# A change to a kernel

A Trainium2 kernel in raw Bass. Each change is traced through the code before it is run; then its result is given, and at the end why.

## The inputs

From the reference program:

~~~python
D_MODEL = 1024
BATCH = 1
SEQ = 1024
DEPTH = 1
DEC_BATCH = 8
DEC_SEQ = 4
PAST_LEN = 4096
PAGE_SIZE = 128
HEAD_DIM = 64
ATT_HEADS = 8
ATT_KV_HEADS = 2
ATT_REP = ATT_HEADS // ATT_KV_HEADS
CMP_BLOCK = 32
CMP_STRIDE = 16
CMP_HIDDEN = 64
SEL_BLOCK = 64
SEL_TOPN = 16
WINDOW = 512
SEL_Q_BLOCK = 64
WIN_Q_BLOCK = 128
N_BUCKETS = 32
MAX_DISTANCE = 128
SSD_HEADS = 8
SSD_HEAD_DIM = 64
SSD_GROUPS = 2
SSD_REP = SSD_HEADS // SSD_GROUPS
SSD_STATE = 64
SSD_CONV = 4
SSD_CHUNK = 128
D_ATT = ATT_HEADS * HEAD_DIM
D_SSD = SSD_HEADS * SSD_HEAD_DIM
D_MIX = D_ATT + D_SSD
D_KV = ATT_KV_HEADS * HEAD_DIM
D_CONV = D_SSD + 2 * SSD_GROUPS * SSD_STATE
D_FF = ((8 * D_MODEL // 3 + 255) // 256) * 256
OFF_KV = D_ATT
OFF_GATE = OFF_KV + 6 * D_KV
OFF_Z = OFF_GATE + 3 * ATT_HEADS
OFF_XBC = OFF_Z + D_SSD
OFF_DT = OFF_XBC + D_CONV
D_IN = OFF_DT + SSD_HEADS
RMS_EPS = 1e-6
SEL_FORCE = 1e30
kernel_name = 'hymba_nsa_ssd_step'
~~~

The reference program's inputs, by name, type and shape:

~~~text
x_prompt: float32 [1, 1024, 1024]
x_sample: float32 [8, 4, 1024]
cache_k_cmp: float32 [1, 320, 128, 2, 64]
cache_v_cmp: float32 [1, 320, 128, 2, 64]
cache_k_sel: float32 [1, 320, 128, 2, 64]
cache_v_sel: float32 [1, 320, 128, 2, 64]
cache_k_win: float32 [1, 8, 512, 2, 64]
cache_v_win: float32 [1, 8, 512, 2, 64]
state_conv: float32 [1, 8, 3, 768]
state_ssm: float32 [1, 8, 8, 64, 64]
page_table: int32 [8, 32]
norm_mix: float32 [1, 1024]
w_in: float32 [1, 1024, 2592]
q_norm: float32 [1, 64]
k_norm: float32 [1, 64]
cmp_pe: float32 [1, 2, 32, 64]
cmp_w1: float32 [1, 2, 32, 64, 64]
cmp_w2: float32 [1, 2, 64, 64]
rel_bias: float32 [32, 8]
conv_w: float32 [1, 4, 768]
conv_b: float32 [1, 768]
dt_bias: float32 [1, 8]
a_log: float32 [1, 8]
d_skip: float32 [1, 8]
ssd_norm: float32 [1, 512]
w_out: float32 [1, 1024, 1024]
norm_ffn: float32 [1, 1024]
w_gate: float32 [1, 1024, 2816]
w_up: float32 [1, 1024, 2816]
w_down: float32 [1, 2816, 1024]
~~~

## The kernel

This version passes the check below. Parts that the changes do not touch are left out, as marked.

~~~python
import math
from collections import deque, namedtuple
from contextlib import ExitStack, contextmanager
import numpy as np
import concourse.bass as bass
from concourse import mybir
from concourse.alu_op_type import AluOpType as ALU
ACT = mybir.ActivationFunctionType
AX = mybir.AxisListType
F32 = mybir.dt.float32
U32 = mybir.dt.uint32
I32 = mybir.dt.int32
P = 128
DM, SEQ, DB, DS, PAST, PAGE = 1024, 1024, 8, 4, 4096, 128
HD, NH, NG, REP = 64, 8, 2, 4
CSTRIDE, CHID, SELB, TOPN, WIN = 16, 64, 64, 15, 512
# ... lines 17 to 27 left out
NT = SEQ // P
# ... lines 29 to 33 left out
BIASW = 384
# ... lines 35 to 38 left out
def _shape_constants():
# ... lines 40 to 42 left out
    parts = {
# ... lines 44 to 60 left out
    at, out = 0, []
# ... lines 62 to 90 left out
def stage(nc, names):
    with ExitStack() as ctx:
# ... lines 93 to 102 left out
        with nc.Block() as block:
            @block.sync
            def _(sp):
                nums.sort()
                first = 0
                for i in range(1, len(nums) + 1):
                    if i == len(nums) or nums[i] != nums[i - 1] + 1:
                        sp.sem_clear(range(nums[first], nums[i - 1] + 1))
                        first = i
# ... lines 112 to 120 left out
BCOPIES = 16
T_ORDER = (1, 3, 5, 7, 6, 4, 2, 0)
Q_PAIRS = [(t, g) for t in T_ORDER for g in range(NG)]
W_RING, X_RING, EV_RING, RAW_RING = 3, 3, 3, 3
PIECE = TOK // 3
CONV, ROWS, ZGATE, NORM, SMALL = "conv", "rows", "z", "norm", "small"
# ... lines 127 to 134 left out
def double_queries(sp, m, n, rp, half=0):
# ... lines 136 to 139 left out
def stage_project(nc, io, m):
# ... lines 141 to 144 left out
    kind = [x[0] for x in blocks]
# ... lines 146 to 148 left out
    by_act = [kind[b] == CONV for b, p in items]
# ... lines 150 to 164 left out
    TA, TB, SUMS, SIDE = m.bank[4], m.bank[5], m.bank[6], m.bank[7]
# ... lines 166 to 174 left out
    m.bias = early("bias", [P, NH, 256])
# ... lines 176 to 183 left out
    x = b_("x_tile", [P, X_RING, DM])
    ut_0 = b_("u_whole", [P, KT, P])
    w1 = Region(nc, m.kd_start, m.kd_end)("cmp_w1_twice", [P, 2, CSTRIDE, 2, CHID])
    z_ = Region(nc, m.z_start, m.z_end)
# ... lines 188 to 193 stand in the diff
    gain_rows = z_("gain_rows", [KT + 2, P])
    warm = z_("warm", [P, 1])
    junk = z_("junk", [P, DM], mybir.dt.bfloat16)
    N_CMP = SEQ // CSTRIDE
    pe_rows = z_("cmp_pe_rows", [2 * CSTRIDE, 2, P])
    pe_T = z_("cmp_pe_T", [P, 2, 2 * CSTRIDE])
    w2 = z_("cmp_w2_early", [CHID, 2, HD])
    up = z_("second_half", [CHID, 2, NG, N_CMP + 2])
    hid = z_("hidden", [CHID, 2, NG, N_CMP])
    sqc = z_("kc_square", [N_CMP, DKV])
    ut_1 = z_("u_whole_odd", [P, KT, P])
# ... lines 205 to 210 left out
    first = Region(nc, m.qT_start, m.qT_start + 2 * SEQ * 4)
    raw_first = first("w_in_first", [P, RAW_RING, 4, P])
    kc = first("kc_tok", [N_CMP, DKV])
    low_kc = first("kc_low", [P, NG, N_CMP])
# ... lines 215 to 229 left out
    FIRST_WIN = (SEQ - WIN) // P
# ... lines 231 to 234 left out
    with stage(nc, "x_loaded*3 raw_landed*3 first_landed*3 w_first w_hi w_ready x_root x_scaled x_turned u_whole u_hi u_ready projected taken_a "
# ... lines 236 to 247 left out
        def taken(engine, i):
            engine.wait_ge(s.taken_a if by_act[i] else s.taken_v, taken_before[i])
# ... lines 250 to 259 left out
        def load_parameters(sp):
            for dst, src, sem in (
# ... lines 262 to 268 left out
                sp.dma_start(dst, src, allow_slow_non_contiguous=True).then_inc(sem, 16)
        N_PARAMS = 10
        with nc.Block() as block:
            @block.sync
            def _(sp):
# ... lines 274 to 287 left out
                def store_back(b, i):
# ... lines 289 to 301 left out
                    if which in (4, 5):
# ... lines 303 to 305 left out
                        dst = out_tiles(prompt_out[which])[:, lo - FIRST_WIN:hi - FIRST_WIN, :]
                    else:
                        dst = out_tiles(prompt_out[which])[:, lo:hi, :]
                    sp.dma_start(dst, src[:, lo:hi, :] if which in (3, 5) else stage_rows[:, 0:hi - lo, :]).then_inc(sem, 16)
                def window_caches():
                    flat = lambda o: o.rearrange("o b t g d -> (o b) t (g d)")
                    for dst, old in ((io.s_k_win, io.cache_k_win), (io.s_v_win, io.cache_v_win)):
                        sp.dma_start(flat(dst)[:, 0:WIN - DS, :], flat(old)[:, DS:WIN, :]).then_inc(s.kept, 16)
# ... lines 314 to 335 left out
                for b in range(W_RING, len(blocks)):
                    load_w(b, 0)
                    load_w(b, 1)
                    if 3 <= b < 7:
# ... lines 340 to 347 stand in the diff
                        sp.dma_start(io.s_conv.rearrange("o b k c -> (o b k) c"), tail_rows[0:24, :]).then_inc(s.tail_stored, 16)
                        window_caches()
                    done = b - 4
# ... lines 351 to 354 left out
                    if done in slot_of and kind[done] in (ROWS, NORM):
                        for i in range(3):
                            store_back(done, i)
# ... lines 358 to 368 stand in the diff
                    double_queries(sp, m, q, 0).then_inc(m.q_first, 16)
                    double_queries(sp, m, q, 0, 1).then_inc(m.q_first, 16)
                flat = lambda o: o.rearrange("o b t g d -> (o b) t (g d)")
                for dst, new in ((io.s_k_win, io.kw_new), (io.s_v_win, io.vw_new)):
                    sp.dma_start(flat(dst)[:, WIN - DS:WIN, :], new.rearrange("(b t) c -> b t c", b=DB)).then_inc(s.kept, 16)
                sp.wait_ge(s.tail_stored, 32)
                sp.wait_ge(s.kept, 16 * 4)
                sp.wait_ge(s.bias_loaded, 16 * (P // BCOPIES))
            @block.tensor
            def _(pe):
# ... lines 379 to 431 left out
                def compress(kv):
                    if kv == 0:
                        pe.wait_ge(s.w1_loaded, 16 * 8)
                        pe.wait_ge(s.tail_taken, 2)
                        pe.wait_ge(s.bias_row, 1)
# ... lines 437 to 454 left out
                def turn_kc():
                    pe.wait_ge(s.kc_normed, 1)
                    nc.tensor.transpose(SIDE[:, 0:N_CMP], kc[:, :], c("ident")[0:N_CMP, 0:N_CMP]).then_inc(s.kc_turned, 1)
# ... lines 458 to 467 left out
                nc.tensor.transpose(SUMS[:, 0:KT + 2], gain_rows[:, :], c("ident")[0:KT + 2, 0:KT + 2]).then_inc(s.gains_turned, 1)
# ... lines 469 to 518 left out
            def _(act):
                chain = Chain(act, s.act_c)
                def statistics(j):
# ... lines 522 to 524 left out
                    nc.scalar.activation(x_rstd[0:r, j:j + 1], ss[0:r, at:at + 1], ACT.Sqrt, scale=1.0 / DM,
                                         bias=c("eps")[0:r, :]).then_inc(s.x_root, 1)
                def u_hi(j):
                    for h in range(2):
                        act.wait_ge(s.u_whole, 2 * j + h + 1)
                        nc.scalar.activation(u[:, HI, 4 * h:4 * h + 4, j * P:j * P + rows[j]],
                                             ut_of(j)[:, 4 * h:4 * h + 4, 0:rows[j]], ACT.Copy).then_inc(s.u_hi, 1)
                def w_hi(b, half):
# ... lines 533 to 538 left out
                    nc.scalar.activation(wp[:, b % W_RING, HI, 4 * half:4 * half + 4, 0:width],
                                         raw_of(q)[:, :, 0:width], ACT.Copy).then_inc(s.w_hi, 1)
                def take_conv(i):
# ... lines 542 to 547 left out
                    if p < 2:
                        nc.scalar.activation(ev[:, slot_of[b], lo:lo + PIECE], bank[:, 0:PIECE], ACT.Copy).then_inc(s.taken_a, 1)
                        return
                    nc.scalar.activation(ev[:, slot_of[b], lo:lo + PROMPT_END], bank[:, 0:PROMPT_END], ACT.Copy)
                    nc.scalar.activation(raws[:, b, :, 3:3 + DS], bank[:, PROMPT_END:PIECE].rearrange(
                        "p (b t) -> p b t", b=DB), ACT.Copy).then_inc(s.taken_a, 1)
# ... lines 554 to 558 left out
                    nc.scalar.activation(m.xc[:, b, 0:SEQ], ev[:, slot_of[b], 0:SEQ], ACT.Identity,
                                         bias=m.convb[:, b:b + 1], scale=m.convw[:, 0, b:b + 1])
                    nc.scalar.activation(m.xc[:, b, SEQ:TOK].rearrange("p (b t) -> p b t", b=DB), raws[:, b, :, 0:DS],
                                         ACT.Identity, bias=m.convb[:, b:b + 1],
                                         scale=m.convw[:, 0, b:b + 1]).then_inc(s.tapped, 1)
# ... lines 564 to 568 left out
                def hide(kv):
                    act.wait_ge(s.added, kv + 1)
                    nc.scalar.activation(hid[:, kv, :, 0:N_CMP - 1], up[:, kv, :, 0:N_CMP - 1], ACT.Silu,
                                         bias=m.cmp_pre[:, kv:kv + 1]).then_inc(s.hidden_done, 1)
                def softplus():
                    act.wait_ge(s.low_ready, 1)
                    for rows_, tiles in dt_parts:
                        chain(nc.scalar.activation(t2[rows_, tiles, :], t1[rows_, tiles, :], ACT.Exp))
                    nc.scalar.activation(m.alog[:, :], m.alog[:, :], ACT.Exp).then_inc(s.head_decay, 1)
                    for rows_, tiles in dt_parts:
                        nc.scalar.activation(t2[rows_, tiles, :], t2[rows_, tiles, :], ACT.Ln,
                                             bias=c("one")[rows_, :]).then_inc(s.log_ready, 1)
# ... lines 581 to 584 left out
                        act.wait_ge(s.summed, x_ - 1)
                    nc.scalar.activation(sq[:, x_ % 2, :], m.bank[i % 4][:, 0:PIECE], ACT.Square).then_inc(s.squared, 1)
                def keys_hi(b):
                    br, src = blocks[b][1] // 2 - 1, ev[:, slot_of[b], 3:3 + SEQ]
# ... lines 589 to 597 stand in the diff
                    if x_ >= 2:
                        taken(act, norms[x_ - 2])
                    nc.scalar.activation(rs[:, x_ % 2, :], SUMS[:, 0:PIECE], ACT.Sqrt, scale=1.0 / HD, bias=c("eps")).then_inc(s.rooted, 1)
                def copy_back(b, i):
                    k = n_back[b, i]
                    lo, hi = back_groups[i]
                    bank, which = (TA, TB)[k % 2], blocks[b][1]
                    act.wait_ge(s.turned_back, k + 1)
                    t, r = hi - lo, rows[lo]
                    src = bank[0:r, 0:t * P].rearrange("p (t c) -> p t c", t=t)
                    if kind[b] == ZGATE:
                        act.wait_ge(s.bias_stored, 16)
                        act.wait_ge(s.page_row, 1)
                        act.wait_ge(s.kc_stats, 1)
                        y = nc.scalar.activation(m.z[0:r, lo:hi, which * P:(which + 1) * P], src, ACT.Silu)
                    elif kind[b] == SMALL:
                        src = bank[0:r, 0:t * 32].rearrange("p (t c) -> p t c", t=t)
                        nc.scalar.activation(m.gates[0:r, lo:hi, :], src[:, :, 0:3 * NH], ACT.Sigmoid)
                        y = nc.scalar.activation(m.dt[0:r, lo:hi, 0:8], src[:, :, 3 * NH:32], ACT.Copy)
                    elif which in (3, 5):
                        act.wait_ge(s.tail_turned, 2)
                        y = nc.scalar.activation(m.v[0:r, lo:hi, 0 if which == 3 else 1, :], src, ACT.Copy)
                    else:
# ... lines 621 to 624 left out
                        y = nc.scalar.activation(kout[0:r, q % 2, 0:t * P], bank[0:r, 0:t * P], ACT.Copy)
                    y.then_inc(s.copied_back, 1)
                act.dma_start(m.consts[:, 0:P + 1], io.consts[:, 0:P + 1]).then_inc(s.consts_in, 16)
                for dst, src in ((gain_rows[0:KT, :], io.norm_mix.rearrange("o (c p) -> (o c) p", p=P)),
                                 *[(gain_rows[KT + i:KT + i + 1, h * HD:(h + 1) * HD], g) for i, g in
                                   enumerate((io.q_norm, io.k_norm)) for h in range(2)]):
                    act.dma_start(dst, src).then_inc(s.gains_in, 16)
# ... lines 632 to 652 left out
                for i, (b, p) in enumerate(items):
# ... lines 654 to 664 left out
                    if b == FIRST_NORM and p == 0:
                        nc.scalar.activation(st[:, 2:4], st[:, 0:2], ACT.Sqrt, scale=1.0 / HD,
                                             bias=c("eps")[0:N_CMP, :]).then_inc(s.kc_root, 1)
# ... lines 668 to 688 left out
            def _(pool):
                def w_lo(b):
                    width = sum(y[1] for y in blocks[b][2])
                    for half in range(2):
# ... lines 693 to 697 left out
                        nc.gpsimd.tensor_tensor(low, raw_of(q)[:, :, 0:width],
                                                wp[:, b % W_RING, HI, 4 * half:4 * half + 4, 0:width].bitcast(F32),
                                                ALU.subtract).then_inc(s.w_ready, 1)
# ... lines 701 to 717 left out
            def _(dve):
# ... lines 719 to 734 left out
                def u_lo(j):
                    r = slice(j * P, j * P + rows[j])
                    for h in range(2):
                        dve.wait_ge(s.u_hi, 2 * j + h + 1)
                        nc.vector.tensor_tensor(u[:, LO, 4 * h:4 * h + 4, r], ut_of(j)[:, 4 * h:4 * h + 4, 0:rows[j]],
                                                u[:, HI, 4 * h:4 * h + 4, r].bitcast(F32), ALU.subtract).then_inc(s.u_ready, 1)
                def w_lo_first(half):
                    dve.wait_ge(s.w_hi, half + 1)
                    nc.vector.tensor_tensor(wp[:, 0, LO, 4 * half:4 * half + 4, :], raw_of(half),
                                            wp[:, 0, HI, 4 * half:4 * half + 4, :].bitcast(F32),
                                            ALU.subtract).then_inc(s.w_first, 1)
# ... lines 746 to 759 left out
                def take(i):
# ... lines 761 to 763 left out
                    if p == 0:
# ... lines 765 to 768 left out
                        else:
                            old = b - EV_RING
                            dve.wait_ge(s.conv_done, 2 * (old + 1))
                            dve.wait_ge(s.tail_kept, old + 1)
# ... lines 773 to 789 left out
                def take_compressed(kv):
# ... lines 791 to 797 left out
                    nc.vector.tensor_reduce(st[:, 0:2], sqc[:, :].rearrange("p (g d) -> p g d", g=NG), AX.X,
                                            ALU.add).then_inc(s.taken_cmp, 1)
                def norm_kc():
                    dve.wait_ge(s.kc_root, 1)
                    dve.wait_ge(m.params_in, 16 * N_PARAMS)
                    chain(nc.vector.reciprocal(st[:, 2:4], st[:, 2:4]))
                    k3 = kc[:, :].rearrange("p (g d) -> p g d", g=NG)
                    chain(nc.vector.tensor_tensor(k3, k3, st[:, 2:4].unsqueeze(2).broadcast_to([N_CMP, NG, HD]), ALU.mult))
                    nc.vector.tensor_tensor(k3, k3, m.kn[0:N_CMP, :].unsqueeze(1).broadcast_to([N_CMP, NG, HD]),
# ... lines 807 to 824 stand in the diff
                    for rows_, tiles in dt_parts:
                        n_, r = tiles.stop - tiles.start, rows_.stop
                        x_, low = m.dt[rows_, tiles, 0:8], t1[rows_, tiles, :]
                        chain(nc.vector.tensor_tensor(x_, x_, m.dtb[rows_, :].unsqueeze(1).broadcast_to([r, n_, 8]), ALU.add))
# ... lines 829 to 842 left out
                def normed(i):
# ... lines 844 to 868 left out
                    if p == 2:
                        dve.wait_ge(s.taken_v, taken_before[i])
                        dst = m.ksTs if which == 2 else m.kwTs
                        nc.vector.tensor_copy(dst[:, :], ev[:, slot_of[b], 3 + SEQ:3 + TOK]).then_inc(s.keys_done, 1)
# ... lines 873 to 887 left out
                for j in range(3, n):
                    scale_x(j)
                    make_u(j)
                    u_lo(j)
                    if j == 5:
# ... lines 893 to 899 stand in the diff
                nc.vector.tensor_copy(pe_T[:, :, :], SIDE[:, 320:384].rearrange("p (k t) -> p k t", k=2))
                chain(nc.vector.tensor_scalar(m.rowf[:, :], SIDE[:, 256:256 + 2 * DB], 8.0, c("p_mod"), ALU.mult, ALU.add))
                nc.vector.tensor_copy(m.rows[:, :], m.rowf[:, :]).then_inc(s.page_row, 1)
                for i, (b, p) in enumerate(items):
                    if kind[b] == CONV and p == 2:
                        taps(b)
                    if i == last_item[6] + 1:
                        for h, (lo, hi) in enumerate(((0, 4), (4, 6))):
                            dve.wait_ge(s.tail_turned, h + 1)
                            nc.vector.tensor_copy(tail_rows[:, lo * P:hi * P], SIDE[0:27, 0:(hi - lo) * P]
# ... lines 910 to 937 left out
    sb = Region(nc, m.work_end, m.mix_start)
# ... lines 939 to 944 left out
def stage_ssd(nc, io, m):
    c = m.c
    sb = Region(nc, m.qT_start, m.work_end)
# ... lines 948 to 961 left out
    sums = sb("dta_sums", [P, 3, NT, 8])
# ... lines 963 to 973 left out
    XT, SIDE, SEG0, TURN, Y, YO, ST = 0, 1, 2, 4, 5, 6, 7
# ... lines 975 to 988 left out
    with stage(nc, "padded zeroed db_ready sums_ready sums_taken ex_ready s0_turned s0_taken cm_ready cpad_ready diag_ready bm_ready "
# ... lines 990 to 992 left out
        with nc.Block() as block:
# ... lines 994 to 1106 left out
            def _(act):
# ... lines 1108 to 1117 left out
                def square(i):
                    act.wait_ge(s.gated, i + 1)
                    for g in range(NG):
                        x = nc.scalar.activation(junk[0:rows[i], :], out(i)[:, 256 * g:256 * (g + 1)], ACT.Square,
                                                 accum_out=ysum[0:rows[i], 0, i, g:g + 1])
                        chain(x)
                def roots(a, b):
                    chain(nc.scalar.activation(ysum[:, 1, a:b, :], ysum[:, 0, a:b, :], ACT.Ln, scale=1.0 / 256,
                                               bias=c("eps")))
# ... lines 1127 to 1150 left out
            def _(pool):
# ... lines 1152 to 1158 left out
                def to_end(i):
# ... lines 1160 to 1163 left out
                    dst = xes[:, :] if i == 0 else xe[:, i % 2, :]
# ... lines 1165 to 1185 left out
            def _(dve):
                chain = Chain(dve, s.dve_c)
                def prologue():
# ... lines 1189 to 1204 left out
                    nc.vector.tensor_tensor(sums_s[:, DIFF, :], sums_s[:, TOT, :], sums_s[:, AC, :],
                                            ALU.subtract).then_inc(s.sums_taken, 1)
# ... lines 1207 to 1230 left out
                def front(i):
# ... lines 1232 to 1242 left out
                    nc.vector.tensor_copy(bt[0:r, i % 2, :], m.bank[SIDE][0:r, 0:P]).then_inc(s.bt_ready, 1)
# ... lines 1244 to 1310 left out
def stage_prompt_attention(nc, io, m):
    c = m.c
    assert SEQ // SELB <= 16
    sb = Region(nc, m.prompt_att_start, m.work_end)
    BEHIND, RING_P = 2, 3
    psel = sb("p_sel", [P, RING_P, 2, SEQ])
    pwc = sb("p_win_cmp", [P, RING_P, 2, 704])
    SLOTS_P = 8
    pt = sb("p_T", [P, 4, 2, 2, P])
# ... lines 1320 to 1325 stand in the diff
    CMP, SEL, WINB = 0, 1, 2
    CC = 640
    units = [(t, g, rp) for t, g in pairs for rp in range(2)]
    win_tiles = lambda t: min(t, 4) + 1
    cmp_keys = lambda t: 8 * t + 7
    keys_of = lambda t, branch: (t + 1) * P if branch == 0 else win_tiles(t) * P
    def pt_slot(F):
        x = F % SLOTS_P
# ... lines 1334 to 1336 left out
    def tiles(u):
        t = units[u][0]
        return ([(SEL, k, k * P, P) for k in range(t + 1)] +
                [(WINB, t + 1 - win_tiles(t) + k, k * P, P) for k in range(win_tiles(t))] + [(CMP, 0, CC, cmp_keys(t))])
    def fills(u):
        x = tiles(u)
        return [x[i:i + 2] for i in range(0, len(x), 2)]
    first_fill = [0]
# ... lines 1345 to 1351 stand in the diff
        return range(n * i // 4, n * (i + 1) // 4)
    def halves(n):
        return [(a, min(a + 512, n)) for a in range(0, n, 512)]
    def cmp_at(n):
        return 1024 * (n % 2) + 704
    def near(n, keys):
        at, a = 1024 * (n % 2), max(0, keys - 256)
        return slice(at + a, at + keys), slice(256 - keys + a, 256)
    weighed_at, turned_at, pending = {}, {}, deque()
    for u in range(U + BEHIND):
        for i in range(4):
            for f in share(u - BEHIND, i) if u >= BEHIND else ():
                pending.append((u - BEHIND, f))
# ... lines 1365 to 1370 left out
    def head(u, r):
        t, g, rp = units[u]
        return g * REP + 2 * rp + r
    w = place_compression(nc, m)
    with stage(nc, "gates_out gates_in tables cmp_loaded q_second q_loaded*2 q_split scored prepared exp_done rated scaled turned copied_v copied_a weighted o_taken dve_c pool_c") as s:
        def copied(engine, F):
            engine.wait_ge(s.copied_a if by_act[F] else s.copied_v, copies_before[F])
        with nc.Block() as block:
            @block.sync
            def _(sp):
# ... lines 1381 to 1386 left out
                def gates_by_row():
                    sp.wait_ge(s.gates_out, 16)
                    for b in range(DB):
                        for g in range(NG):
                            src = bass.AP(io.gate_dram.tensor, b * DS * 3 * NH + g * 3 * REP, [[3 * NH, DS], [3, REP], [1, 3]])
                            p0 = (b % B4) * 32 + g * 16
                            sp.dma_start(m.gate_rows[p0:p0 + 16, b // B4, :], src).then_inc(s.gates_in, 16)
                def sample_bias_tables(p0):
                    for q in range(DS):
                        sp.dma_start(m.srow[p0 + q * REP:p0 + (q + 1) * REP, :],
                                     bass.AP(m.bias_dram.tensor, (p0 // 16) % NG * REP * BCOPIES * BIASW + 127 - q,
                                             [[BCOPIES * BIASW, REP], [1, 132]])).then_inc(s.tables, 16)
# ... lines 1399 to 1402 left out
                for n, (t, g) in list(enumerate(pairs))[Q_RAW:]:
# ... lines 1404 to 1408 left out
                    if n == 7:
# ... lines 1410 to 1412 left out
                        sp.dma_start(m.ssdn, bass.AP(io.ssd_norm.tensor, 0, [[0, P], [1, DSSD]])).then_inc(m.ssm_loaded, 16)
# ... lines 1414 to 1422 left out
            def _(pe):
                def scores(u, i):
                    t, g, rp = units[u]
                    n, branch = 4 * u + i, i // 2
# ... lines 1427 to 1429 left out
                    keys = keys_of(t, branch)
                    lo = (t + 1) * P - keys
                    parts = [(m.bank[2 * (n % 2) + h][:, 0:b - a], m.kd[:, branch, g, lo + a:lo + b])
# ... lines 1433 to 1439 left out
                    mm.then_inc(s.scored, 1)
                def turn(v, f):
                    t, g, rp = units[v]
                    F = first_fill[v] + f
                    if F >= 3:
                        copied(pe, F - 3)
                    for k, (br, _, col, width) in enumerate(fills(v)[f]):
                        pe.wait_ge(s.scaled, 2 * v + (1 if br == SEL else 2))
# ... lines 1448 to 1452 left out
                def weigh(v, f):
                    t, g, rp = units[v]
                    F = first_fill[v] + f
# ... lines 1456 to 1477 left out
            def copy(engine, v, f):
                F = first_fill[v] + f
                engine.wait_ge(s.turned, F + 1)
                if F >= SLOTS_P:
                    engine.wait_ge(s.weighted, F - SLOTS_P + 1)
                widths = [x[3] for x in fills(v)[f]]
                dst, src = pt_slot(F), m.bank[4 + F % 3][:, :].rearrange("p (k r q) -> p k r q", k=2, r=2)
                whole = sum(1 for x in widths if x == P)
                parts = [(dst[:, 0:whole, :, :], src[:, 0:whole, :, :])] if whole else []
                if whole < len(widths):
                    parts.append((dst[0:widths[-1], whole, :, :], src[0:widths[-1], whole, :, :]))
                for to, have in parts:
                    x = nc.scalar.activation(to, have, ACT.Copy) if by_act[F] else nc.vector.tensor_copy(to, have)
                x.then_inc(s.copied_a if by_act[F] else s.copied_v, 1)
            def region(n, keys):
                return m.psum[:, 1024 * (n % 2):1024 * (n % 2) + keys]
            @block.scalar
            def _(act):
                def exps(u, i):
                    t, g, rp = units[u]
                    n, branch, r = 4 * u + i, i // 2, i % 2
                    act.wait_ge(s.prepared, n + 1)
                    if u >= RING_P:
# ... lines 1501 to 1511 stand in the diff
                    for i in range(4):
                        if u >= BEHIND:
                            for f in share(u - BEHIND, i):
                                if by_act[first_fill[u - BEHIND] + f]:
# ... lines 1516 to 1519 left out
            def _(pool):
                chain = Chain(pool, s.pool_c)
                def split_queries(u):
                    n, rp = divmod(u, 2)
# ... lines 1524 to 1529 left out
                    if u >= Q_UNITS:
                        pool.wait_ge(s.scored, 4 * (u - Q_UNITS + 1))
                    raw, part = qd[:, n % Q_RAW, 2 * rp:2 * rp + 2, :], qs[:, u % Q_UNITS, :, :, :]
                    chain(nc.gpsimd.tensor_copy(part[:, HI, :, :], raw))
                    nc.gpsimd.tensor_tensor(part[:, LO, :, :], raw, part[:, HI, :, :].bitcast(F32),
                                            ALU.subtract).then_inc(s.q_split, 1)
                for u in range(3):
                    split_queries(u)
                for u in range(U):
                    if u + 3 < U:
                        split_queries(u + 3)
                    t, g, rp = units[u]
                    gate = lambda r, br: m.gates[:, t, 3 * head(u, r) + br:3 * head(u, r) + br + 1]
                    pool.wait_ge(s.rated, 2 * u + 1)
                    for r in range(2):
                        p = psel[:, u % RING_P, r, 0:(t + 1) * P]
                        x = nc.gpsimd.tensor_scalar(p, p, scale[:, u, r, SEL:SEL + 1], gate(r, SEL), ALU.mult, ALU.mult)
                    x.then_inc(s.scaled, 1)
                    pool.wait_ge(s.rated, 2 * u + 2)
                    for r in range(2):
                        for br, p in ((WINB, pwc[:, u % RING_P, r, 0:win_tiles(t) * P]), (CMP, pwc[:, u % RING_P, r, CC:CC + cmp_keys(t)])):
                            x = nc.gpsimd.tensor_scalar(p, p, scale[:, u, r, br:br + 1], gate(r, br), ALU.mult, ALU.mult)
                    x.then_inc(s.scaled, 1)
# ... lines 1553 to 1590 stand in the diff
                    sc = scale[:, u, :, brs]
                    chain(nc.vector.tensor_scalar(sc, sums[:, u, :, brs], 1e-30, None, ALU.max))
                    nc.vector.reciprocal(sc, sc).then_inc(s.rated, 1)
                def take_o(v):
                    t, g, rp = units[v]
                    dve.wait_ge(s.weighted, burst_end[v])
                    k = 2 * g + rp
# ... lines 1598 to 1619 left out
SLOTS = 8
HW_ = CSTRIDE * DKV // 2
def sample_order():
    comp = lambda u, qs=range(8): [("comp", u, q) for q in qs]
    keys = lambda hb, js=range(8): [("keys", hb, j, b) for j in js for b in range(B4)]
# ... lines 1625 to 1663 left out
def sample_attention(nc, io, m, w):
    c = m.c
    order, chunks = sample_order(), sample_chunks()
    at = {fill: f for f, fill in enumerate(order)}
# ... lines 1668 to 1673 left out
    def by_act(f):
        kind = order[f][0]
# ... lines 1676 to 1682 left out
    with stage(nc, "turned copied_v copied_a used grouped win_k_in win_v_in shifted added hidden_done projected "
# ... lines 1684 to 1695 left out
        with nc.Block() as block:
            @block.sync
            def _(sp):
# ... lines 1699 to 1706 left out
                def store(hb):
                    sp.wait_ge(s.o_ready, hb + 1)
                    for b in range(B4):
                        t0 = (hb * B4 + b) * DS
                        dst = io.o_dram[t0:t0 + DS, :].rearrange("t (g r d) -> t g r d", g=NG, r=REP)
# ... lines 1712 to 1724 left out
            def _(pool):
                for n, chunk in enumerate(chunks):
                    if n >= RING:
# ... lines 1728 to 1730 left out
                        elif kind == "keys":
                            pool.wait_ge(s.turned, at["keys", hb, 4 * h + 2 * sh + 1, chunks[n - RING][4]] + 1)
# ... lines 1733 to 1746 left out
            def _(pe):
# ... lines 1748 to 1853 left out
                def weigh(f, hb, i):
# ... lines 1855 to 1864 left out
                    for k in range(4):
                        n = 4 * i + k
                        rows = P if n < 38 else DS
                        bank, col = (7, 0) if n < 32 or n == 39 else (6, 0) if n < 34 else (6, P)
# ... lines 1869 to 1892 left out
            def copy(engine, f):
# ... lines 1894 to 1898 left out
                dst = w.kcT[:, 512 * i:512 * (i + 1)] if kind == "kc" else w.fill[:, f % SLOTS, :]
                parts = [(dst, bank[:, :])]
                if kind == "weights" and i == 9:
                    parts = [(dst[:, 0:256], bank[:, 0:256]), (dst[0:DS, 256:512], bank[0:DS, 256:512])]
# ... lines 1903 to 2141 left out
    sb = Region(nc, m.sample_end, m.work_end)
# ... lines 2143 to 2394 left out
        region = mid if n < 11 else top
# ... lines 2396 to 2629 left out
def stage_ffn_down(nc, io, m):
# ... lines 2631 to 2633 left out
    sb = Region(nc, m.w_down_at, m.end)
# ... lines 2635 to 2648 left out
    with stage(nc, "w_hi w_split g_hi g_split used h_loaded*2 y_ready stored*2 sample_low sample_sum") as s:
# ... lines 2650 to 2671 left out
        with nc.Block() as block:
# ... lines 2673 to 2677 left out
            def _(sp):
# ... lines 2679 to 2687 left out
                def body(t, n, groups):
                    first, last = n == 0, n == trips + 1
# ... lines 2690 to 2717 left out
            def _(act):
                def body(t, n, groups):
                    for q, (g, x) in enumerate(groups):
                        i = tile(t, n, x)
                        if n == 0 and (g, 0) == (g, x):
                            for f in range(g * GR, (g + 1) * GR):
# ... lines 2724 to 2726 left out
                                nc.scalar.activation(whi[:, f, :], m.w_down_whole[f][:, :], ACT.Copy).then_inc(s.w_hi, 1)
                        landed(act, t, n, q)
                        free(act, s.used, t, n, q, RG)
                        nc.scalar.activation(gp[:, q % RG, HI, :, 0:i.rows], gr[:, q % RR, :, 0:i.rows],
                                             ACT.Copy).then_inc(s.g_hi, 1)
# ... lines 2732 to 2734 left out
                for h in range(2):
                    nc.scalar.activation(sample_low[0:NS, h * NC:(h + 1) * NC], m.bank[x.banks[h]][NS:2 * NS, :],
                                         ACT.Copy).then_inc(s.sample_low, 1)
# ... lines 2738 to 2766 left out
            def _(dve):
# ... lines 2768 to 2781 left out
                def body(t, n, groups):
                    for q, (g, x) in enumerate(groups):
                        i = tile(t, n, x)
                        if n == 0 and x == 0:
                            for f in range(g * GR, (g + 1) * GR):
                                dve.wait_ge(s.w_hi, f + 1)
                                nc.vector.tensor_tensor(wlo[:, f, :], m.w_down_whole[f][:, :], whi[:, f, :].bitcast(F32),
                                                        ALU.subtract).then_inc(s.w_split, 1)
                        dve.wait_ge(s.g_hi, value(t, n, N, q + 1))
                        low = (gp[:, q % RG, HI, :, NS:2 * NS] if t is None and n == trips + 1 else gp[:, q % RG, LO, :, 0:i.rows])
                        nc.vector.tensor_tensor(low, gr[:, q % RR, :, 0:i.rows],
                                                gp[:, q % RG, HI, :, 0:i.rows].bitcast(F32), ALU.subtract).then_inc(s.g_split, 1)
# ... lines 2794 to 2803 left out
        self.nc, self.at, self.end = nc, start, end
# ... lines 2805 to 2810 left out
class Memory:
    def __init__(self, nc):
        self.psum = nc.alloc_psum_tensor("banks", [P, 8 * 512], F32)
# ... lines 2814 to 2816 left out
        sb = Region(nc, start, end)
# ... lines 2818 to 2823 left out
        self.alog = sb("alog", [P, 8])
        self.dskip = sb("dskip", [P, 8])
        self.rows = sb("rows", [P, 2 * DB], U32)
        self.srow = sb("srow", [P, 132])
# ... lines 2828 to 2833 stand in the diff
        self.ksTs = sb("ksTs", [P, NS])
        self.kwTs = sb("kwTs", [P, NS])
        self.dt_start = sb.at
        self.dt = sb("dt", [P, NT + 1, 16])
        self.cmp_pre = sb("cmp_pe_sum", [CHID, 2])
        self.kcd = sb("kc_parts", [P, NG, SEQ // CSTRIDE], F32R)
# ... lines 2840 to 2849 left out
        self.kd = sb("key_parts", [P, 2, NG, SEQ], F32R)
# ... lines 2851 to 2860 left out
    def c(self, name):
        a, b = CONST_COLS[name]
        return self.consts[:, a:b]
# ... lines 2864 to 2904 left out
        aps[name] = nc.dram_tensor(name, shape, F32, kind="Internal").ap()
# ... lines 2906 to 2908 left out
~~~

## The check

Each version is built for the chip and then run in the instruction-level simulator with its race detector on. The run must end, and the outputs must be finite and agree with the reference within bounds. A version can fail by a data race, a semaphore race, a deadlock, NaN or inf, wrong values, a read of memory that it has not written, or a refusal by the build. The simulator fills memory that was never written with NaN and refuses most reads of bytes that still belong to an earlier tile.

## Change 1, to the kernel above

~~~diff
--- before.py
+++ after.py
@@ -188,6 +188,7 @@
     m.relx = z_("relx", [NBUCK + 1, NH])
     m.onehot = z_("onehot", [NBUCK + 1, BIASW])
     m.biasrow = z_("biasrow", [NH, BIASW])
+    m.biasneg = z_("biasrow_negated", [NH, BIASW])
     m.pages = z_("pages", [16, 2 * DB], I32)
     m.pagef = z_("pagef", [16, 2 * DB])
     m.rowf = z_("rowf", [P, 2 * DB])
@@ -340,8 +341,9 @@
                         load_compression((b - 3) // 2, (b - 3) % 2)
                     if b == 5:
                         sp.wait_ge(s.bias_row, 1)
-                        sp.dma_start(m.bias_dram, m.biasrow[:, :].unsqueeze(1).broadcast_to([NH, BCOPIES, BIASW])
-                                     ).then_inc(s.bias_stored, 16)
+                        for dst, row in ((m.bias_dram, m.biasrow), (m.negbias_dram, m.biasneg)):
+                            sp.dma_start(dst, row[:, :].unsqueeze(1).broadcast_to([NH, BCOPIES, BIASW])
+                                         ).then_inc(s.bias_stored, 16)
                     if b == 9:
                         sp.wait_ge(s.tail_taken, 2)
                         sp.dma_start(io.p_conv[0, 0, :, :], tail_rows[24:27, :]).then_inc(s.tail_stored, 16)
@@ -358,11 +360,11 @@
                 for k in range(2):
                     sp.wait_ge(s.stored[k], staged_dmas[k])
                 sp.wait_ge(s.stored_v, 16 * 5)
-                sp.wait_ge(s.bias_stored, 16)
+                sp.wait_ge(s.bias_stored, 32)
                 sp.wait_ge(s.keys_split, 2 * 2)
                 for p0 in range(0, P, BCOPIES):
                     sp.dma_start(m.bias[p0:p0 + BCOPIES, :, :],
-                                 bass.AP(m.bias_dram.tensor, 127 - p0, [[BIASW - 1, BCOPIES], [BCOPIES * BIASW, NH], [1, 256]])
+                                 bass.AP(m.negbias_dram.tensor, 127 - p0, [[BIASW - 1, BCOPIES], [BCOPIES * BIASW, NH], [1, 256]])
                                  ).then_inc(s.bias_loaded, 16)
                 sp.wait_ge(s.taken_v, taken_before[last_item[SECOND_Q]])
                 for q in range(2):
@@ -589,9 +591,9 @@
                     act.wait_ge(s.keys_done, br + 1)
                     if br == 0:
                         act.wait_ge(s.cmp_summed, 2)
-                    nc.scalar.activation(m.kd[0:64, br, 0, :], src[0:64, :], ACT.Copy)
-                    nc.scalar.activation(m.kd[64:P, br, 1, :], src[64:P, :], ACT.Copy).then_inc(s.keys_hi, 1)
-                    nc.scalar.activation(m.kd[0:64, br, 1, :], src[64:P, :], ACT.Copy).then_inc(s.keys_split, 1)
+                    nc.scalar.activation(m.kd[0:64, br, 0, :], src[0:64, :], ACT.Copy, scale=-1.0)
+                    nc.scalar.activation(m.kd[64:P, br, 1, :], src[64:P, :], ACT.Copy, scale=-1.0).then_inc(s.keys_hi, 1)
+                    nc.scalar.activation(m.kd[0:64, br, 1, :], src[64:P, :], ACT.Copy, scale=-1.0).then_inc(s.keys_split, 1)
                 def roots(i):
                     x_ = norms.index(i)
                     act.wait_ge(s.summed, x_ + 1)
@@ -807,18 +809,21 @@
                                             ALU.mult).then_inc(s.kc_normed, 1)
                 def take_kc():
                     dve.wait_ge(s.kc_turned, 1)
-                    nc.vector.tensor_copy(m.kcd[0:64, 0, :], SIDE[0:64, 0:N_CMP])
-                    nc.vector.tensor_copy(m.kcd[0:64, 1, :], SIDE[64:P, 0:N_CMP])
-                    nc.vector.tensor_copy(m.kcd[64:P, 0, :], SIDE[0:64, 0:N_CMP])
-                    chain(nc.vector.tensor_copy(m.kcd[64:P, 1, :], SIDE[64:P, 0:N_CMP]))
-                    nc.vector.tensor_copy(low_kc[64:P, 0, :], SIDE[0:64, 0:N_CMP])
-                    chain(nc.vector.tensor_copy(low_kc[64:P, 1, :], SIDE[64:P, 0:N_CMP]))
+                    minus = lambda dst, src: nc.vector.tensor_scalar(dst, src, -1.0, None, ALU.mult)
+                    minus(m.kcd[0:64, 0, :], SIDE[0:64, 0:N_CMP])
+                    minus(m.kcd[0:64, 1, :], SIDE[64:P, 0:N_CMP])
+                    minus(m.kcd[64:P, 0, :], SIDE[0:64, 0:N_CMP])
+                    chain(minus(m.kcd[64:P, 1, :], SIDE[64:P, 0:N_CMP]))
+                    minus(low_kc[64:P, 0, :], SIDE[0:64, 0:N_CMP])
+                    chain(minus(low_kc[64:P, 1, :], SIDE[64:P, 0:N_CMP]))
                     nc.vector.tensor_tensor(m.kcd[64:P, :, :], low_kc[64:P, :, :], m.kcd[64:P, :, :].bitcast(F32), ALU.subtract)
                 def keys_lo(b):
                     br, src = blocks[b][1] // 2 - 1, ev[:, slot_of[b], 3:3 + SEQ]
                     dve.wait_ge(s.keys_hi, br + 1)
-                    nc.vector.tensor_tensor(m.kd[64:P, br, 0, :], src[0:64, :], m.kd[0:64, br, 0, :].bitcast(F32), ALU.subtract)
-                    nc.vector.tensor_tensor(m.kd[64:P, br, 1, :], src[64:P, :], m.kd[64:P, br, 1, :].bitcast(F32), ALU.subtract).then_inc(s.keys_split, 1)
+                    nc.vector.scalar_tensor_tensor(m.kd[64:P, br, 0, :], src[0:64, :], -1.0, m.kd[0:64, br, 0, :].bitcast(F32),
+                                                   ALU.mult, ALU.subtract)
+                    nc.vector.scalar_tensor_tensor(m.kd[64:P, br, 1, :], src[64:P, :], -1.0, m.kd[64:P, br, 1, :].bitcast(F32),
+                                                   ALU.mult, ALU.subtract).then_inc(s.keys_split, 1)
                 def low_steps():
                     dve.wait_ge(s.copied_back, n_back[kind.index(SMALL), 2] + 1)
                     dve.wait_ge(m.params_in, 16 * N_PARAMS)
@@ -893,7 +898,8 @@
                         dve.wait_ge(s.pages_in, 16)
                         nc.vector.tensor_copy(m.pagef[:, :], m.pages[:, :]).then_inc(s.page_float, 1)
                 dve.wait_ge(s.bias_mm, 1)
-                nc.vector.tensor_copy(m.biasrow[:, :], SUMS[0:NH, 0:BIASW]).then_inc(s.bias_row, 1)
+                nc.vector.tensor_copy(m.biasrow[:, :], SUMS[0:NH, 0:BIASW])
+                nc.vector.tensor_scalar(m.biasneg[:, :], SUMS[0:NH, 0:BIASW], -1.0, None, ALU.mult).then_inc(s.bias_row, 1)
                 dve.wait_ge(s.state_turned, 1)
                 nc.vector.tensor_copy(raws[:, :, :, 0:3], SIDE[:, 0:6 * 24].rearrange("p (c b t) -> p c b t", c=6, b=DB)
                                       ).then_inc(s.state_taken, 1)
@@ -1320,6 +1326,7 @@
     qs = sb("q_parts", [P, Q_UNITS, 2, 2, P], F32R)
     U = NT * NG * 2
     negmax = sb("neg_max", [P, U, 2, 3])
+    farmin = sb("far_min", [P, 4])
     sums = sb("row_sums", [P, U, 2, 3])
     scale = sb("row_scale", [P, U, 2, 3])
     qd, pairs = m.qd, Q_PAIRS
@@ -1345,7 +1352,7 @@
     for u in range(U):
         first_fill.append(first_fill[-1] + len(fills(u)))
     LAG, TOGETHER_P, O_SLOTS = 2, 4, 4
-    by_act = [True for F in range(first_fill[-1])]
+    by_act = [F % 4 != 3 for F in range(first_fill[-1])]
     copies_before = [sum(1 for x in by_act[:F + 1] if x == by_act[F]) for F in range(first_fill[-1])]
     def share(u, i):
         n = len(fills(u))
@@ -1501,11 +1508,12 @@
                         act.wait_ge(s.turned, first_fill[u - RING_P + 1])
                     keys = keys_of(t, branch)
                     br, dst = (SEL, psel) if branch == 0 else (WINB, pwc)
-                    x = nc.scalar.activation(dst[:, u % RING_P, r, 0:keys], region(n, keys), ACT.Exp, bias=negmax[:, u, r, br:br + 1], accum_out=sums[:, u, r, br:br + 1])
+                    x = nc.scalar.activation(dst[:, u % RING_P, r, 0:keys], region(n, keys), ACT.Exp, scale=-1.0,
+                                             bias=negmax[:, u, r, br:br + 1], accum_out=sums[:, u, r, br:br + 1])
                     if branch == 1:
                         at = cmp_at(n)
                         x = nc.scalar.activation(pwc[:, u % RING_P, r, CC:CC + cmp_keys(t)], m.psum[:, at:at + cmp_keys(t)],
-                                                 ACT.Exp, bias=negmax[:, u, r, CMP:CMP + 1],
+                                                 ACT.Exp, scale=-1.0, bias=negmax[:, u, r, CMP:CMP + 1],
                                                  accum_out=sums[:, u, r, CMP:CMP + 1])
                     x.then_inc(s.exp_done, 1)
                 for u in range(U + BEHIND):
@@ -1553,38 +1561,34 @@
             @block.vector
             def _(dve):
                 chain = Chain(dve, s.dve_c)
-                def add_bias(u, i):
-                    t, g, rp = units[u]
-                    n, branch = 4 * u + i, i // 2
-                    bias = m.bias[:, head(u, i % 2), :]
-                    keys = keys_of(t, branch)
-                    x, y = near(n, keys)
-                    parts = [(m.psum[:, x], bias[:, y])]
-                    if branch == 1:
-                        if t >= 4:
-                            parts.append((m.psum[:, 1024 * (n % 2):1024 * (n % 2) + P], c("far")))
-                        first = max(0, 8 * t - 9)
-                        col = 159 + 16 * (first - 8 * t)
-                        at = cmp_at(n)
-                        parts.append((m.psum[:, at + first:at + cmp_keys(t)], bias[:, col:256:16]))
-                    for k, (x, table) in enumerate(parts):
-                        x = nc.vector.tensor_tensor(x, x, table, ALU.add)
-                    return chain(x)
                 def prepare(u, i):
                     t, g, rp = units[u]
                     n, branch, r = 4 * u + i, i // 2, i % 2
-                    dve.wait_ge(s.scored, n + 1)
-                    add_bias(u, i)
+                    bias = m.bias[:, head(u, r), :]
                     keys = keys_of(t, branch)
                     br = SEL if branch == 0 else WINB
-                    x = nc.vector.tensor_reduce(negmax[:, u, r, br:br + 1], region(n, keys), AX.X, ALU.max, negate=True)
+                    start, first, at = 1024 * (n % 2), max(0, 8 * t - 9), cmp_at(n)
+                    dve.wait_ge(s.scored, n + 1)
                     if branch == 1:
-                        at = cmp_at(n)
+                        old = m.psum[:, start:start + P]
+                        recent = m.psum[:, at + first:at + cmp_keys(t)]
+                        col = 159 + 16 * (first - 8 * t)
+                        if t >= 4:
+                            nc.vector.tensor_tensor(old, old, c("far"), ALU.subtract)
+                        chain(nc.vector.tensor_tensor(recent, recent, bias[:, col:256:16], ALU.add))
+                    limit = 3e38
+                    if keys > 256:
+                        limit = farmin[:, n % 4:n % 4 + 1]
+                        chain(nc.vector.tensor_reduce(limit, m.psum[:, start:start + keys - 256], AX.X, ALU.min))
+                    x, y = near(n, keys)
+                    mx = nc.vector.tensor_tensor_reduce(m.psum[:, x], m.psum[:, x], bias[:, y], 1.0, limit, ALU.add, ALU.min,
+                                                        negmax[:, u, r, br:br + 1])
+                    if branch == 1:
                         chain(nc.vector.tensor_reduce(negmax[:, u, r, CMP:CMP + 1], m.psum[:, at:at + cmp_keys(t)], AX.X,
-                                                      ALU.max, negate=True))
-                        x = nc.vector.tensor_scalar(negmax[:, u, r, CMP:CMP + 1], negmax[:, u, r, CMP:CMP + 1], 1e29, None,
-                                                    ALU.min)
-                    x.then_inc(s.prepared, 1)
+                                                      ALU.min))
+                        mx = nc.vector.tensor_scalar(negmax[:, u, r, CMP:CMP + 1], negmax[:, u, r, CMP:CMP + 1], 1e29, None,
+                                                     ALU.min)
+                    mx.then_inc(s.prepared, 1)
                 def rate(u, part):
                     dve.wait_ge(s.exp_done, 4 * u + 2 * part + 2)
                     brs = slice(SEL, SEL + 1) if part == 0 else slice(CMP, WINB + 1, WINB - CMP)
@@ -2828,6 +2832,7 @@
         self.gates = sb("gates", [P, NT + 1, 3 * NH])
         self.gate_rows = sb("gate_rows", [P, 2, 3])
         self.bias_dram = nc.dram_tensor("bias_by_distance", (NH, BCOPIES, BIASW), F32, kind="Internal").ap()
+        self.negbias_dram = nc.dram_tensor("bias_negated", (NH, BCOPIES, BIASW), F32, kind="Internal").ap()
         self.g_dram = nc.dram_tensor("g_by_feature", (P, DFF // P, TOK), F32, kind="Internal").ap()
         self.base_end = sb.at
         self.qTs = sb("qTs", [P, REP, NS])
~~~

### Trace

1. The hunks, in the diff's order:
 - `m.biasneg` [8, 384] F32 is added in the z region.
 - SP at b == 5 now issues two stores, each incrementing `bias_stored` by 16.
 - The wait before the bias load goes from 16 to 32, and the load source becomes `negbias_dram`.
 - `keys_hi` writes `m.kd` with scale -1.
 - `take_kc` negates `kcd` and `low_kc`; `keys_lo` uses `scalar_tensor_tensor`.
 - DVE writes `biasneg` from SUMS, and `bias_row` moves to that write.
 - `farmin` [128, 4] is added.
 - `by_act` becomes `F % 4 != 3`.
 - Both Exp calls take scale -1.
 - `add_bias` is removed and `prepare` is rewritten around `tensor_tensor_reduce`.
 - `negbias_dram` is added.

2. Space. `biasneg` costs 384*4 = 1536 bytes per partition. The printed z region holds: relx 32, onehot, biasrow and biasneg 4608, pages, pagef and rowf 192, gain_rows 512, warm 4, junk 2048, pe_rows 1024, pe_T 256, w2 512, up 1056, hid 1024, sqc 512, ut_1 4096. That is 15876. `m.z` is indexed by 9 tiles and 512 columns, which suggests 18432 bytes, leaving at most 2556. Lines 205 to 210 are left out, so the total cannot be completed. `farmin` itself holds 16 bytes. No printed line shows an overflow.

3. Production of the negated row. DVE copies SUMS[0:8, 0:384] to `biasrow`, then multiplies SUMS by -1 into `biasneg`, which carries `.then_inc(s.bias_row, 1)`. Is `biasrow` complete when `bias_row` is 1? The Trainium skill's VectorE page has the next op start after the pipe of the one before has drained unless it is not held. Here both inputs are PSUM quadrant 0 and both outputs are SBUF quadrant 0, so the second may start early; however the queue is strict FIFO, and two ops of equal length leave the first finished before the last column of the second. SP's `wait_ge(s.bias_row, 1)` precedes both stores. Closed.

4. Stores and their semaphore. At b == 5, SP issues DMA A (`bias_dram` from `biasrow`) and DMA B (`negbias_dram` from `biasneg`), with no wait between them. Each adds 16. The waits on `bias_stored`:
 - SP waits for 32 before reading `negbias_dram`. That is the total, so both have landed.
 - ACT in `copy_back`, for a ZGATE block, still has `act.wait_ge(s.bias_stored, 16)`.
 The second is untouched by the diff. Before the change there was one DMA and 16 was its total; now the total is 32.

5. What does the ACT wait protect? The next write is `nc.scalar.activation(m.z[0:r, lo:hi, ...], src, ACT.Silu)`. `biasrow` and `biasneg` lie in `Region(nc, m.z_start, m.z_end)`, the bytes that `m.z` takes. The companions `page_row` and `kc_stats` guard other early tenants of that region. So the wait must cover the reads of both DMAs, and 16 covers only half of the count.

6. Can queue order rescue it? Both DMAs come from SP. The Trainium skill's DMA page says that completion is not FIFO per issuing engine, that two DMAs through one engine are not ordered, and that with two in flight on one semaphore the engine increments of the later can fill the count of the earlier. So 16 can be met by A alone, by B alone, or by a mixture. That wait alone does not keep ACT from writing Silu values over partitions 0 to 7 while `biasneg` is still unread, and even `biasrow` is no longer guaranteed by it.

7. Does another edge order B before the ACT wait? `page_row` comes from DVE after the pages work, `kc_stats` from the compressed keys, and `turned_back` from PE. None is printed as following `bias_stored` at 32. The only wait for 32 stands after SP's block loop and after `stored_v` 80. The order of the blocks is left out, but ZGATE blocks are copied back within the item loop, and nothing printed has ACT wait for `bias_loaded` first. The suspicion stands: one wait, two unordered increments that can meet it, and behind it a possible overwrite.

8. Keys. `kd[0:64, br, 0]` = round(-k). The low part is (k * -1) - hi for both groups, so hi + low = -k. In the second op the output equals in1 element for element, and ACT's third copy reads `src`, not `kd`. For `kcd`, `low_kc` is negated before the hi is subtracted, after the chain. The printed prompt scores read `m.kd`; the samples' new keys use `ksTs` and `kwTs`, which stay positive, and `srow` reads the positive `bias_dram`. The signs agree.

9. `prepare`, first trip: u = 0, t = 1, i = 0, n = 0, keys = 256. `near` gives psum 0:256 and bias 0:256, and limit is 3e38. The output is -s - b, and its min is -max, which is the bias of Exp(-x + negmax). Correct.
 Middle: t = 5, branch 1, n odd or even: keys 640. `old` takes columns 0:128 minus far; `recent` runs from 704 + 31 to 704 + 47, with col = 159 + 16*(31 - 40) = 15, and 15:256:16 gives 16 columns, matching 47 - 31. The chain covers both. `farmin` then reduces 0:384, chained, and the fused op covers 384:640. Every key enters once.
 Last: t = 0, keys 128, bias 128:256; cmp_keys 7, first 0, col 159, 7 columns (159 to 255). Correct. A fully masked row gives about 1e30, clamped to 1e29, and Exp of -1e30 + 1e29 is 0.

10. Operands. The fused op has one PSUM tensor, one SBUF tensor and a [P, 1] SBUF pointer scalar, all from partition 0; its output is F32 in PSUM. The Trainium skill's rule of at most one PSUM input holds. Slot n % 4 of `farmin` is read by the immediately following op. The CMP reduce follows `recent`'s chain, and `prepared` sits on the last op.

11. `by_act`. F = 0, 1, 2 go to ACT and F = 3 to DVE. `copies_before` counts per engine, `copied` chooses the matching semaphore, and PE waits on F - 3 before reusing bank 4 + F % 3. ACT already skips fills by `by_act`. DVE's loop of copies is left out, so nothing against it can be shown.

12. Weighing. The arithmetic closes. The fault that remains is `act.wait_ge(s.bias_stored, 16)` against two in-flight stores. It is met in stage_project, before anything in attention. The wait itself is ambiguous before the ACT write that could race with DMA B's read, so a semaphore race is forecast first, with the data race over `biasneg` as its possible consequence and the nearest alternative.

Verdict before the run: it fails with a semaphore race (chance of passing: 14 in 100).

### Result

The version failed with a semaphore race.

~~~text
SemaphoreRace: Activation (I-2633) waits for semaphore $177 bias_stored_0 >= 16, which can be met by SP (I-184) (incremented it to 16) and also by SP (I-185) (incremented it to 32): on hardware the wait may pass after either.
~~~

## Trying a fix

Steps 4 to 6 already found this fault. I-184 and I-185 are the stores into `bias_dram` and `negbias_dram` at `b == 5`; each adds 16 to `bias_stored`, and ACT's untouched `act.wait_ge(s.bias_stored, 16)` in `copy_back` counts one of them. The wait has to count both, 32, because `m.z` overwrites both rows.

~~~diff
--- before.py
+++ after.py
@@ -609,5 +609,5 @@
                     src = bank[0:r, 0:t * P].rearrange("p (t c) -> p t c", t=t)
                     if kind[b] == ZGATE:
-                        act.wait_ge(s.bias_stored, 16)
+                        act.wait_ge(s.bias_stored, 32)
                         act.wait_ge(s.page_row, 1)
                         act.wait_ge(s.kc_stats, 1)
~~~

With 32, the full total, neither store alone can meet the wait, and both rows have been read before Silu writes `m.z`. SP issues both stores back to back without waiting for ACT between them, so no new cycle arises. The risk is a second fault that the first one hid: the fused reduce in `prepare` and its accumulator output, the left-out copy loop of the vector engine under the new `by_act`, or the readers of the negated keys. Chance of passing: 66 in 100.

The patched version passed the check.

The pass confirms that 32 in `copy_back` removes the race on `bias_stored`, and that no check fault hid behind it; the patched version was not run on a chip. The patch cures the fault and keeps the whole change. It gives up only the chance for ACT to go on before both stores have landed. SP, the other printed waiter on `bias_stored`, already counts 32, so no printed place is left to mend.

## Why change 1 failed

The message reports that either store's increment can meet the wait. The increment that a wait for 16 leaves uncounted is ordered neither after the wait nor after the counted one. The Trainium skill's DMA page gives the ground: only the full count of all increments in flight shows that every store has landed. Before the change a single store fed the semaphore, so 16 was its full total and the ACT wait was exact.

On a chip. A count of 16 can arrive while either store is still reading its row, so that wait alone does not keep ACT from overwriting it. How often that would happen is not run.

The trace in hindsight. The forecast was right. Steps 4 to 6 decided it. Recounted, step 2 gives 15876 and at most 2556, and step 9 gives 16 and 7 columns; both hold. Step 10 is too wide where it gives the fused op a [P, 1] pointer scalar: that is so only for `keys > 256`, and otherwise `limit` is the immediate 3e38, as step 9 has it.

Step 2 rested on left-out lines for the region's total, step 7 for the block order, and step 11 for DVE's copy loop. Step 9's "about 1e30" for a masked row is a guess, as the constants are not printed. The patched version's pass settles for the check the doubts over space, signs, the fused reduce and the split copies. The trace named no second fault, only the data race over `biasneg` as a consequence; the patched version's wait for 32 closes that as well.

To carry over. When a change adds a second DMA on an existing semaphore, find every wait on that semaphore on every engine and compare it with the new total, above all a wait that guards reuse of the DMA's source bytes. A smaller count may stay where it covers all that the wait protects and each increment left uncounted is ordered after the wait, or after the increments that the wait counted.
